# A change to a kernel

A Trainium2 kernel in Tile. Each change is traced through the code before it is run; then its result is given, and at the end why.

## The inputs

From the reference program:

~~~python
D_MODEL = 1024
BATCH = 1
SEQ = 512
DEPTH = 2
N_MIXERS = 2
N_RWKV_LAYERS = (DEPTH + 1) // 2
N_DSA_LAYERS = DEPTH // 2
N_META = 16
D_FF = 2816
NORM_EPS = 1e-6
HEAD_DIM = 64
ROPE_DIM = HEAD_DIM // 4
ROPE_THETA = 500000.0
RWKV_HEADS = D_MODEL // HEAD_DIM
D_DECAY_LORA = 64
D_AAA_LORA = 64
D_GATE_LORA = 160
RWKV_LN_EPS = 64e-5
ATT_HEADS = D_MODEL // HEAD_DIM
ATT_KV_HEADS = 4
ATT_GROUP = ATT_HEADS // ATT_KV_HEADS
IDX_HEADS = 8
IDX_DIM = 64
TOPK_MAX = 256
Q_BLOCK = 128
ATT_Q_W = ATT_HEADS * HEAD_DIM
ATT_KV_W = ATT_KV_HEADS * HEAD_DIM
IDX_Q_W = IDX_HEADS * IDX_DIM
ATT_SPLITS = (ATT_Q_W, ATT_Q_W + ATT_KV_W, ATT_Q_W + 2 * ATT_KV_W,
              ATT_Q_W + 2 * ATT_KV_W + IDX_Q_W, ATT_Q_W + 2 * ATT_KV_W + IDX_Q_W + IDX_DIM)
ATT_IN_W = ATT_Q_W + 2 * ATT_KV_W + IDX_Q_W + IDX_DIM + IDX_HEADS
kernel_name = "hybrid_rwkv7_dsa_macaron"
_drawn_inputs = setup_inputs
def setup_inputs(seed: int = 0) -> dict:
    key = jax.random.key(seed)
    ks = jax.random.split(key, 32)
    f32 = jnp.float32
    def nrm(k, shape, scale):
        return jax.random.normal(k, shape, f32) * scale
    D = D_MODEL
    A = N_RWKV_LAYERS
    S = N_DSA_LAYERS
    return {
        "x": nrm(ks[0], (BATCH, SEQ, D), 1.0),
        "meta": nrm(ks[1], (N_META, D), 1.0),
        "norm_g": 1.0 + nrm(ks[2], (DEPTH, 3, D), 0.02),
        "ffn_w_in": nrm(ks[3], (DEPTH, 2, D, 2 * D_FF), D ** -0.5),
        "ffn_w_out": nrm(ks[4], (DEPTH, 2, D_FF, D), D_FF ** -0.5),
        "rk_mix": jax.random.uniform(ks[5], (A, 6, D), f32),
        "rk_w_r": nrm(ks[6], (A, D, D), D ** -0.5),
        "rk_w_k": nrm(ks[7], (A, D, D), D ** -0.5),
        "rk_w_v": nrm(ks[8], (A, D, D), D ** -0.5),
        "rk_w_o": nrm(ks[9], (A, D, D), D ** -0.5),
        "rk_w0": -0.6 + nrm(ks[10], (A, D), 0.3),
        "rk_w1": nrm(ks[11], (A, D, D_DECAY_LORA), D ** -0.5),
        "rk_w2": nrm(ks[12], (A, D_DECAY_LORA, D), 0.1 * D_DECAY_LORA ** -0.5),
        "rk_a0": nrm(ks[13], (A, D), 0.1),
        "rk_a1": nrm(ks[14], (A, D, D_AAA_LORA), D ** -0.5),
        "rk_a2": nrm(ks[15], (A, D_AAA_LORA, D), 0.1 * D_AAA_LORA ** -0.5),
        "rk_g1": nrm(ks[16], (A, D, D_GATE_LORA), D ** -0.5),
        "rk_g2": nrm(ks[17], (A, D_GATE_LORA, D), D_GATE_LORA ** -0.5),
        "rk_k_k": 0.85 + nrm(ks[18], (A, D), 0.05),
        "rk_k_a": 1.0 + nrm(ks[19], (A, D), 0.05),
        "rk_r_k": nrm(ks[20], (A, RWKV_HEADS, HEAD_DIM), 0.1),
        "rk_lnx_g": 1.0 + nrm(ks[21], (A, D), 0.02),
        "rk_lnx_b": nrm(ks[22], (A, D), 0.02),
        "at_w_in": nrm(ks[23], (S, D, ATT_IN_W), D ** -0.5),
        "at_q_g": 1.0 + nrm(ks[24], (S, HEAD_DIM), 0.02),
        "at_k_g": 1.0 + nrm(ks[25], (S, HEAD_DIM), 0.02),
        "at_w_o": nrm(ks[26], (S, ATT_Q_W, D), ATT_Q_W ** -0.5),
    }
def setup_inputs(seed=0):
    import zlib
    import numpy as np
    out = dict(_drawn_inputs(seed))
    spreads = {}
    factors = {'rk_w1': 5.015,
     'rk_w2': 4.946,
     'rk_k_k': 5.362,
     'rk_lnx_g': 3.678,
     'rk_lnx_b': 3.611,
     'at_q_g': 8.0,
     'at_k_g': 8.0}
    for name, (base, spread) in spreads.items():
        noise = np.random.default_rng([zlib.crc32(name.encode()), seed]).standard_normal(out[name].shape)
        drawn = base * np.exp(spread * noise) if base else spread * noise
        out[name] = __import__('jax').numpy.asarray(drawn.astype(out[name].dtype))
    for name, factor in factors.items():
        out[name] = (out[name] * factor).astype(out[name].dtype)
    return out
~~~

## The kernel

This version passes the check below. Parts that the changes do not touch are left out, as marked.

~~~python
import math
from contextlib import ExitStack
import numpy as np
import concourse.bass as bass
import concourse.tile as tile
from concourse import mybir
from concourse._compat import with_exitstack
F32 = mybir.dt.float32
F32R = mybir.dt.float32r
I32 = mybir.dt.int32
AF = mybir.ActivationFunctionType
OP = mybir.AluOpType
AX = mybir.AxisListType
D = 1024
DT = 8
T = 528
NMETA = 16
FF = 2816
FT = 22
# ... lines 20 to 33 stand in the diff
OKA, HW0, HA0 = 152, 160, 168
# ... lines 35 to 55 stand in the diff
    wa2 = [("wa2", m) for m in range(DT)]
    s = [("d", "wk", d) for d in range(DT)]
    for m in range(3, DT):
        for half in range(2):
            s.append(("m", "wk", m, half))
            s += [lora.pop(0) for _ in range(2) if lora]
    for key, at in (("wv", (2, 6, 11, 12, 13, 14, 15)), ("wr", (1,))):
        for d in range(DT):
            s.append(("d", key, d))
# ... lines 65 to 70 left out
def proj_blocks():
    out = []
    for kind, *a in proj_steps():
# ... lines 74 to 81 left out
        elif kind == "g1":
            out += [blk("g1", a[0], m) for m in range(2)]
    return out
def out_blocks():
    s = [blk("g2", k, m) for m in range(DT) for k in range(2)]
    return s + [blk("wo", d, m) for m in range(DT) for d in range(DT)]
def idx_blocks():
    return [("idx", d, g * 292, (g + 1) * 292) for g in range(2) for d in range(DT)]
def kvq_blocks():
# ... lines 91 to 99 stand in the diff
    units, width = [], 0
    for name, *args in stages:
        for piece in f[name](*args):
            w = piece[3] - piece[2]
            if not units or width + w > 1024:
                units.append([])
                width = 0
            units[-1].append((piece, width))
            width += w
    return units
def unit_width(u):
# ... lines 111 to 136 stand in the diff
        while self.nhi <= min(last, n - 1):
            while self.nraw < min(self.nlo + self.raw_bufs, n):
                self._load(self.nraw)
                self.nraw += 1
            r = self.raw[self.nhi]
            hi = self.pool.tile([128, 1024], F32R, name="whi", bufs=self.bufs)
            self.nc.scalar.activation(hi[:, :r.shape[1]], r, AF.Copy)
            self.hi[self.nhi] = hi
            self.nhi += 1
    def split(self, last):
        while self.nlo <= min(last, len(self.units) - 1):
            self.round(self.nlo)
            r = self.raw.pop(self.nlo)
            w = r.shape[1]
            lo = self.pool.tile([128, 1024], F32R, name="wlo", bufs=self.bufs)
            self.nc.vector.tensor_sub(lo[:, :w], r, self.hi[self.nlo][:, :w].bitcast(F32))
            self.lo[self.nlo] = lo
            self.nlo += 1
    def prefetch(self):
        if self.pos < len(self.flat):
            self.split(self.flat[self.pos][0] + self.ahead)
    def take(self, piece):
# ... lines 159 to 166 stand in the diff
class Lag:
    def __init__(self):
        self.queue = []
    def later(self, ticks, f):
        self.queue.append([ticks, f])
    def tick(self):
        now, keep = [], []
        for e in self.queue:
            e[0] -= 1
            (now if e[0] <= 0 else keep).append(e)
        self.queue = keep
        for _, f in now:
            f()
    def flush(self):
        while self.queue:
            self.tick()
class Split:
    def __init__(self, pool, n, r, name, bufs=1):
        self.t0 = r[0]
        self.hi = pool.tile([128, n, r[1] - r[0]], F32R, name=name + "_hi", bufs=bufs)
        self.lo = pool.tile([128, n, r[1] - r[0]], F32R, name=name + "_lo", bufs=bufs)
    def at(self, k, r):
        s = slice(r[0] - self.t0, r[1] - self.t0)
        return self.hi[:, k, s], self.lo[:, k, s]
# ... lines 191 to 208 left out
    return np.concatenate([np.asarray(c[k], np.float32) for k, _ in CST], 1)
@with_exitstack
def trunk(ctx, tc, wall, units, h0, vec, cstd, gqk, out, stop=None, pace=(1.0, 1.0, 1.0, 1.0, 1.0)):
    nc = tc.nc
    consts = ctx.enter_context(tc.tile_pool(name="consts", bufs=1))
    wpool = ctx.enter_context(tc.tile_pool(name="wpool", bufs=1))
    work = ctx.enter_context(tc.tile_pool(name="work", bufs=2))
    psum = ctx.enter_context(tc.tile_pool(name="psum", bufs=1, space=bass.MemoryType.PSUM))
    dram = ctx.enter_context(tc.tile_pool(name="dram", bufs=1, space=bass.MemoryType.DRAM))
# ... lines 218 to 224 stand in the diff
    nc.gpsimd.dma_start(vecs[:, :152], vec)
    cst = {}
    def load_constants(pool, *keys):
        c0 = 0
        for k, w in CST:
            if k in keys:
                cst[k] = pool.tile([128, w], F32, name=k)
                nc.gpsimd.dma_start(cst[k], cstd[:, c0:c0 + w])
            c0 += w
    load_constants(consts, "ident", "bd", "mask", "reset", "hsel")
    ident, bd, mask = cst["ident"], cst["bd"], cst["mask"]
    nc.vector.tensor_scalar(vecs[:, OKA:OKA + 8], vecs[:, KA:KA + 8], -1.0, 1.0, op0=OP.mult, op1=OP.add)
    nc.vector.tensor_scalar(vecs[:, HW0:HW0 + 16], vecs[:, W0:W0 + 16], 0.5, None, op0=OP.mult)
    ones = consts.tile([128, 128], F32, name="ones")
    nc.vector.memset(ones, 1.0 / D)
    small = consts.tile([128, 4], F32, name="small")
    EHALF = math.exp(-0.5)
    for i, v in enumerate((EHALF / 4, -EHALF / 2, EHALF / 2)):
        nc.vector.memset(small[:, i:i + 1], v)
    qtr, nhalf, phalf = (small[:, i:i + 1] for i in range(3))
    scrL = dram.tile([9, 2, 8, CH, CH], F32, name="scrL")
# ... lines 246 to 258 stand in the diff
        nc.tensor.matmul(p, w[0], x[0], start=first, stop=False)
        nc.tensor.matmul(p, w[0], x[1], start=False, stop=False)
        nc.tensor.matmul(p, w[1], x[0], start=False, stop=last)
    def split(hi, lo, src, gp=False):
        nc.scalar.activation(hi, src, AF.Copy)
        if gp:
            nc.gpsimd.tensor_tensor(lo, src, hi.bitcast(F32), op=OP.subtract)
        else:
            nc.vector.tensor_sub(lo, src, hi.bitcast(F32))
    def newton(y, x, it, a):
        nc.vector.tensor_scalar(it, x.bitcast(I32), 1, None, op0=OP.logical_shift_right)
        nc.vector.tensor_scalar(y.bitcast(I32), it, -1.0, 1597463007.0, op0=OP.mult, op1=OP.add)
        for _ in range(3):
            nc.vector.tensor_mul(a, x, y)
            nc.vector.scalar_tensor_tensor(a, a, -0.5, y, op0=OP.mult, op1=OP.mult)
            nc.vector.scalar_tensor_tensor(y, a, 1.5, y, op0=OP.add, op1=OP.mult)
    class Norm:
        def __init__(self, i):
            self.gcol = NG + 8 * i
            self.ss, self.last, self.rstd = {}, {}, {}
        def add(self, d, r, lag=None):
            n = r[1] - r[0]
# ... lines 281 to 287 stand in the diff
                nc.scalar.activation(t[:, :n], hs, AF.Square)
                if 0 < d < DT - 1:
                    add = lambda: nc.vector.tensor_add(self.ss[r][:, :n], self.ss[r][:, :n], t[:, :n])
                    lag.later(1, add) if lag else add()
            lag.later(1, square) if lag else square()
        def stat(self, r, keep=True):
            if r in self.rstd:
                return
# ... lines 296 to 343 stand in the diff
            nc.scalar.activation(g[:, :n], pg[:, :n], AF.Silu)
# ... lines 345 to 437 stand in the diff
            credit += c * pace
            while bg is not None and credit > 0:
                x = next(bg, "end")
                if x == "end":
                    bg = None
                elif x is None:
                    credit = 0.0
                    break
# ... lines 446 to 451 stand in the diff
                assert x is not None
    def until(g, flag, have):
        while g is not None and flag not in have:
            x = next(g, "end")
            assert x is not None and x != "end"
# ... lines 457 to 466 left out
    def proj(R, norm, sp, core, XB):
        r, n, pad, nch = R.r, R.n, R.pad, R.nch
        hn2 = [core.tile([128, 4, 1 + 288], F32, name="ynat", bufs=2) for _ in range(2)]
        hn = [hn2[d // 4][:, d % 4] for d in range(DT)]
        for i in range(2):
            if pad:
# ... lines 473 to 479 stand in the diff
            x = work.tile([128, 288], F32, name="tb", bufs=4)
            nc.vector.scalar_tensor_tensor(x[:, :n], xx[d // 4][:, d % 4, :n], col(MIX + 8 * i + d),
                                           hn[d][:, 1:1 + n], op0=OP.mult, op1=OP.add)
            hi = sp.tile([128, 288], F32R, name="xm_hi", bufs=XB)
            lo = sp.tile([128, 288], F32R, name="xm_lo", bufs=XB)
            def make():
                split(hi[:, :n], lo[:, :n], x[:, :n], gp=True)
# ... lines 487 to 527 left out
            lf = work.tile([128, 288], F32, name="ta")
# ... lines 529 to 537 left out
            s = work.tile([128, 288], F32, name="ta")[:, :n]
            e = work.tile([128, 288], F32, name="tb", bufs=4)[:, :n]
# ... lines 540 to 565 left out
        ps, dec, pl, pg = {}, {}, None, None
        for kind, *st in proj_steps():
            if kind == "d":
                key, d = st
                if d == 0:
                    ps = {m: bank() for m in range(3)}
# ... lines 572 to 579 left out
            elif kind == "m":
                key, m, half = st
# ... lines 582 to 593 left out
            elif kind == "lora":
                key, d = st
# ... lines 596 to 611 left out
            else:
                d = st[0]
                pg = pg or (bank(), bank())
# ... lines 615 to 624 left out
    def prep(R, core):
        n, nch = R.n, R.nch
        q = 96 if R.pad else 128
        nq = n // q
        expand = core.tile([128, 1024], F32, name="prod")
        nc.sync.dma_start(expand[:16], cstd[:16, CST_EXPAND:])
        def squares(m):
            t = work.tile([128, 288], F32, name="pa" if m % 2 else "pb", bufs=1)[:, :n]
            nc.scalar.activation(chunks(t), R.BKV[:, m, :nch, 1], AF.Square, scale=col(KK + m))
            return t
        pss = bbank()
        pv = pss[:, :nq * 16].rearrange("p (q h) -> p q h", h=16)
# ... lines 637 to 648 stand in the diff
        it = work.tile([128, 3, 16], I32, name="kri", bufs=1)[:q, :nq]
        a2 = work.tile([128, 3, 16], F32, name="kra", bufs=1)[:q, :nq]
        newton(rn, ss, it, a2)
        yield 2500
        prt = bbank()
        for i in range(nq):
            nc.tensor.transpose(prt[:16, i * q:(i + 1) * q], rn[:, i], ident[:q, :q])
        rt = work.tile([128, 288], F32, name="wx", bufs=1)[:16]
# ... lines 657 to 694 left out
        for c0, c1, t0 in parts:
# ... lines 696 to 717 left out
    def scan(R, core, S):
# ... lines 719 to 722 left out
        def tiles():
# ... lines 724 to 735 left out
        nxt = tiles()
# ... lines 737 to 740 left out
        for c in range(R.nch):
            bkn, uv = nxt
            more = c + 1 < R.nch
            ry = bbank("ry")
# ... lines 745 to 756 left out
            if more:
                nxt = tiles()
# ... lines 759 to 776 left out
            s3 = sp_.rearrange("p (m i) -> p m i", i=64)
# ... lines 778 to 837 left out
        for m0 in range(0, DT, 4):
# ... lines 839 to 860 left out
    def outproj(R, sp, nxt):
# ... lines 862 to 867 left out
        for m in range(DT):
# ... lines 869 to 872 left out
            t = work.tile([128, 288], F32, name="ta")
# ... lines 874 to 877 left out
            split(hi[:, :n], lo[:, :n], t[:, :n])
            xs[m] = (hi[:, :n], lo[:, :n])
            yield 2 * 339
        for m in range(DT):
            p = bank()
            for d in range(DT):
                mm3(p[:, :n], W.take(blk("wo", d, m)), xs[d], d == 0, d == DT - 1)
            residual(m, r, p[:, pad:n], 1.0)
# ... lines 886 to 932 stand in the diff
    TOK = [(0, 16), (16, 144), (144, 272), (272, 400), (400, 528)]
    load_constants(at, "causal", "cos", "sin")
    gb = at.tile([128, 2, 64], F32, name="gb")
    nc.gpsimd.dma_start(gb, gqk.rearrange("(o a) b -> o a b", o=1).broadcast_to([128, 2, 64]))
    kT = at.tile([128, 4, T], F32, name="kT")
    V = at.tile([128, 5, 256], F32, name="V")
    kiT = at.tile([128, T], F32, name="kiT")
    qiT = [at.tile([128, 4, 128], F32, name=f"qiT{i}") for i in range(4)]
    wi = at.tile([128, 4, 8], F32, name="wi")
    qT = {}
    have = set()
    def rope(x, nh, k, i):
        xv = x.rearrange("p (h e) -> p h e", e=64)[:k, :, 0:16].rearrange("p h (a e) -> p h a e", e=8)
        cs_, sn = (cst[q][:k, None, 8 * i:8 * i + 8].unsqueeze(1).to_broadcast([k, nh, 2, 8])
                   for q in ("cos", "sin"))
        t = work.tile([128, 288], F32, name="pa", bufs=1)
        tv = t.rearrange("p (q h a e) -> p q h a e", q=2, a=2, e=8)
        tc_, ts = (tv[:k, q, :nh] for q in range(2))
        nc.vector.tensor_tensor(tc_, xv, cs_, op=OP.mult)
# ... lines 952 to 980 stand in the diff
        kc = 512 if i else 0
        rope(q[:, 0:kc + 64], kc // 64 + 1, k, i)
        nc.vector.tensor_copy(q[:k, kc + 64:kc + 128], q[:k, kc:kc + 64])
        yield 2500
        p = bbank()
        nc.tensor.transpose(p[:, :k], q[:k, kc:kc + 128], ident[:k, :k])
        nc.scalar.activation(kiT[:, TOK[i][0]:TOK[i][1]], p[:, :k], AF.Copy)
        if i:
            p = bbank()
            pv = p.rearrange("p (m t) -> p m t", t=128)
            for m in range(4):
                nc.tensor.transpose(pv[:, m], q[:, 128 * m:128 * m + 128], ident)
            nc.scalar.activation(qiT[i - 1], pv, AF.Copy)
        yield 800
# ... lines 995 to 997 left out
    def select(i):
# ... lines 999 to 1016 left out
        for t in range(TOPK // 8):
            src = sc if t == 0 else wk
# ... lines 1019 to 1026 left out
    def qknorm(dst, p, k, nh, which):
# ... lines 1028 to 1030 left out
        ss, rs, tt = (st[:k, j, :nh] for j in range(3))
        sq = at.tile([128, 512], F32, name="qsq", bufs=1)
        v3 = lambda ap: ap.rearrange("p (h e) -> p h e", e=64)
        nc.scalar.activation(sq[:k, :w_], p, AF.Square)
        nc.vector.tensor_reduce(ss, v3(sq[:k, :w_]), axis=AX.X, op=OP.add)
        nc.vector.tensor_scalar(ss, ss, 1.0 / 64, EPS, op0=OP.mult, op1=OP.add)
        newton(rs, ss, it, tt)
        nc.vector.tensor_tensor(v3(dst), v3(p), rs.unsqueeze(2).to_broadcast([k, nh, 64]), op=OP.mult)
        nc.vector.tensor_tensor(v3(dst), v3(dst), gb[:k, which:which + 1].to_broadcast([k, nh, 64]), op=OP.mult)
    todo = []
    def flush():
        for f in todo:
# ... lines 1043 to 1059 stand in the diff
            nc.scalar.activation(qT[i][:, 4 * (g - 1):4 * g], pv, AF.Copy)
            if g == 2:
                have.add(("q", i))
        for g in range(3):
            tl = [i for i in toks if i or g == 0]
            ps = {i: bank() for i in tl}
            for d in range(DT):
# ... lines 1067 to 1073 stand in the diff
                yield 650 * len(tl)
# ... lines 1075 to 1086 stand in the diff
                    qknorm(x, ps[i], k, 8, 0)
                    rope(x, 8, k, i)
                    todo.append(lambda i=i, g=g, x=x: heads_q(i, g, x))
                yield 1000
    def attend(i, XO):
# ... lines 1092 to 1094 left out
        on = at.tile([128, 16, 64], F32, name="on", bufs=1)
        sm = at.tile([128, 2, 8], F32, name="sm", bufs=1)
        pr, pt, po = {}, {}, {}
        def logits(hh):
# ... lines 1099 to 1102 left out
            for j, (s0, s1) in enumerate(sg):
                p = bbank()
                nc.tensor.matmul(p[:, :s1 - s0], qT[i][half, c], kT[half, g, s0:s1], start=True, stop=True)
                nc.vector.tensor_tensor_reduce(out=lg[:, s0:s1], in0=p[:, :s1 - s0], in1=b[:, s0:s1],
                                               scale=1.0, scalar=-3e38, op0=OP.add, op1=OP.max,
# ... lines 1108 to 1164 left out
    def ao(XO, r, nxt):
        for m in range(DT):
            p = bank()
            for d in range(DT):
                mm3(p[:, :256], W.take(blk("ao", d, m)), XO.at(d, r), d == 0, d == DT - 1)
            residual(m, r, p[:, :256], 1.0)
            nxt.add(m, r)
            yield 8 * 339
    def chain(*gs):
        for g in gs:
            yield from g
# ... lines 1176 to 1208 stand in the diff
        return a.reshape(-1, DT, 128).transpose(2, 0, 1).reshape(128, -1)
    def pad(a, rows, width, c0=0):
        z = np.zeros((rows, width), np.float32)
        z[:a.shape[0], c0:c0 + a.shape[1]] = a
        return z
    mats = {}
# ... lines 1215 to 1234 left out
def kernel(**inputs):
    import concourse.bacc as bacc
    from concourse.bass_utils import run_bass_kernel_spmd
    arrays, mats = lay_out(inputs)
    units = plan()
# ... lines 1240 to 1248 left out
~~~

## The check

Each version is built for the chip and then run in the instruction-level simulator with its race detector on. The run must end, and the outputs must be finite and agree with the reference within bounds. A version can fail by a data race, a semaphore race, a deadlock, NaN or inf, wrong values, a read of memory that it has not written, or a refusal by the build. The simulator fills memory that was never written with NaN and refuses most reads of bytes that still belong to an earlier tile. Tile gives a tile its slot at its first write; tiles of one tag take their slots in the order in which the code first writes them, while other ready work may be reordered; a deadlock over slots is found when the kernel is built.

## Change 1, to the kernel above

~~~diff
--- before.py
+++ after.py
@@ -20,14 +20,13 @@
 NTOK = 512
 A = (0, 272)
 B = (272, 528)
-AB = (A, B)
 QA = (16, 272)
 QB = (272, 528)
 EPS = 1e-6
 BIG = 1e30
 TOPK = 128
 CH = 32
-GROUPS1 = ((0, 6), (6, 12), (12, 18), (18, 22))
+GROUPS = ((0, 6), (6, 12), (12, 18), (18, 22))
 IDX_W = 584
 KVQ_W = 512
 NG, MIX, W0, A0, KK, KA, RK, LNG, LNB = 0, 48, 96, 104, 112, 120, 128, 136, 144
@@ -35,21 +34,20 @@
 NVEC = 176
 def blk(key, k, m):
     return (key, k, m * 128, (m + 1) * 128)
-def ffn_blocks(l, j, both):
+def ffn_blocks(l, j, groups=(0, 4)):
     win, wout = f"win{l}{j}", f"wout{l}{j}"
-    nhead = 2 if both else 4
     out = []
-    for g, (f0, f1) in enumerate(GROUPS1):
+    for g in range(*groups):
+        f0, f1 = GROUPS[g]
         tiles = []
         for f in range(f0, f1):
             tiles += [f, FT + f]
         if g == 0:
-            out += [blk(win, d, m) for d in range(DT) for m in tiles[:nhead]]
-            tiles = tiles[nhead:]
+            out += [blk(win, d, m) for d in range(DT) for m in tiles[:4]]
+            tiles = tiles[4:]
         out += [blk(win, d, m) for m in tiles for d in range(DT)]
-        pair = 0 if both and g == len(GROUPS1) - 1 else 2
-        out += [blk(wout, f, m) for f in range(f0, f1) for m in range(pair)]
-        out += [blk(wout, f, m) for m in range(pair, DT) for f in range(f0, f1)]
+        out += [blk(wout, f, m) for f in range(f0, f1) for m in range(2)]
+        out += [blk(wout, f, m) for m in range(2, DT) for f in range(f0, f1)]
     return out
 def proj_steps():
     lora = [("lora", key, d) for key in ("lw", "la") for d in range(DT)]
@@ -91,9 +89,9 @@
     return [("kvq", d, g * KVQ_W, (g + 1) * KVQ_W) for g in range(3) for d in range(DT)]
 def ao_blocks():
     return [blk("ao", d, m) for m in range(DT) for d in range(DT)]
-STAGES = (("ffn", 0, 0, False), ("proj",), ("ffn", 0, 0, False), ("out",), ("proj",), ("ffn", 0, 1, False),
-          ("out",), ("ffn", 0, 1, False), ("ffn", 1, 0, True), ("idx",), ("kvq",), ("kvq",),
-          ("ao",), ("ffn", 1, 1, False), ("ao",), ("ffn", 1, 1, False))
+STAGES = (("ffn", 0, 0), ("proj",), ("ffn", 0, 0), ("out",), ("proj",), ("ffn", 0, 1), ("out",), ("ffn", 1, 0),
+          ("ffn", 0, 1), ("idx",), ("kvq",), ("ffn", 1, 0), ("ao",), ("idx",), ("kvq",),
+          ("ffn", 1, 1, (0, 3)), ("ao",), ("ffn", 1, 1, (3, 4)), ("ffn", 1, 1))
 def plan(stages=STAGES):
     f = {"ffn": ffn_blocks, "proj": proj_blocks, "out": out_blocks, "idx": idx_blocks, "kvq": kvq_blocks,
          "ao": ao_blocks}
@@ -111,26 +109,27 @@
     (_, _, c0, c1), at = u[-1]
     return at + c1 - c0
 def pack(units, mats):
-    wall = np.empty((128, sum(unit_width(u) for u in units)), np.float32)
-    c = 0
+    wall, c = np.empty(128 * sum(unit_width(u) for u in units), np.float32), 0
     for u in units:
+        w = unit_width(u)
+        t = wall[c:c + 128 * w].reshape(128, w)
         for (key, k, c0, c1), at in u:
-            wall[:, c + at:c + at + c1 - c0] = mats[key][k * 128:(k + 1) * 128, c0:c1]
-        c += unit_width(u)
+            t[:, at:at + c1 - c0] = mats[key][k * 128:(k + 1) * 128, c0:c1]
+        c += 128 * w
     return wall
 class Weights:
     def __init__(self, nc, pool, wall, units, raw_bufs, bufs, ahead):
         self.nc, self.pool, self.wall, self.units = nc, pool, wall, units
         self.raw_bufs, self.bufs, self.ahead = raw_bufs, bufs, ahead
         self.flat = [(u, p) for u, unit in enumerate(units) for p in unit]
-        self.cols = np.concatenate([[0], np.cumsum([unit_width(u) for u in units])])
+        self.start = 128 * np.concatenate([[0], np.cumsum([unit_width(u) for u in units])])
         self.pos = self.nraw = self.nhi = self.nlo = 0
         self.raw, self.hi, self.lo = {}, {}, {}
     def _load(self, u):
         n = unit_width(self.units[u])
         r = self.pool.tile([128, 1024], F32, name="wraw", bufs=self.raw_bufs)
-        c0 = int(self.cols[u])
-        self.nc.sync.dma_start(r[:, :n], self.wall[:, c0:c0 + n])
+        c0 = int(self.start[u])
+        self.nc.sync.dma_start(r[:, :n], self.wall[c0:c0 + 128 * n].rearrange("(p n) -> p n", n=n))
         self.raw[u] = r[:, :n]
     def round(self, last):
         n = len(self.units)
@@ -159,8 +158,8 @@
         u, (p, at) = self.flat[self.pos]
         assert p == piece, (self.pos, p, piece)
         self.split(u + self.ahead)
-        if self.ahead == 2 and at >= 512:
-            self.round(u + 3)
+        if at >= 512:
+            self.round(u + self.ahead + 1)
         self.pos += 1
         s = slice(at, at + piece[3] - piece[2])
         return self.hi[u][:, s], self.lo[u][:, s]
@@ -218,7 +217,7 @@
     ctx.enter_context(tc.manual_schedule())
     W = Weights(nc, wpool, wall, units, raw_bufs=3, bufs=4, ahead=2)
     h = consts.tile([128, DT, T], F32, name="h")
-    for r in AB:
+    for r in (A, B):
         for d in range(0, DT, 4):
             nc.scalar.dma_start(h[:, d:d + 4, r[0]:r[1]], h0[:, d:d + 4, r[0]:r[1]])
     vecs = consts.tile([128, NVEC], F32, name="vecs")
@@ -246,13 +245,8 @@
     scrT = dram.tile([9, 2, 8, CH, CH], F32, name="scrT")
     def col(c):
         return vecs[:, c:c + 1]
-    state = {"wide": False, "n": 0}
     def bank():
-        tag = "acc"
-        if state["wide"]:
-            tag = ("acc", "acc", "acc", "acc", "bg", "bg", "bg", "ry")[state["n"] % 8]
-            state["n"] += 1
-        return psum.tile([128, 512], F32, name=tag, bufs={"acc": 4, "bg": 3, "ry": 1}[tag])
+        return psum.tile([128, 512], F32, name="acc", bufs=4)
     def bbank(tag="bg"):
         return psum.tile([128, 512], F32, name=tag, bufs={"bg": 3, "ry": 1}[tag])
     def mm3(p, w, x, first, last):
@@ -281,7 +275,7 @@
             hs = h[:, d, r[0]:r[1]]
             def square():
                 if d == 0 or d == DT - 1:
-                    t = work.tile([128, 272], F32, name="rstd" if d else "ss", bufs=3 if d else 2)
+                    t = work.tile([128, 272], F32, name="last" if d else "ss", bufs=2)
                     (self.last if d else self.ss)[r] = t
                 else:
                     t = work.tile([128, 272], F32, name="sq", bufs=1)
@@ -296,48 +290,52 @@
             n = r[1] - r[0]
             q = 68 if n == 272 else 128
             nq = n // q
-            p = bank()
-            for j in range(nq):
-                t = slice(j * q, j * q + q)
-                nc.tensor.matmul(p[:q, j:j + 1], self.ss[r][:, t], ones[:, 0:1], start=True, stop=True)
-            for j in range(nq):
-                t = slice(j * q, j * q + q)
-                nc.tensor.matmul(p[:q, 4 + j:5 + j], self.last[r][:, t], ones[:, 0:1], start=True, stop=True)
+            p = bbank()
+            for src, c in ((self.ss[r], 0), (self.last[r], 4)):
+                for j in range(nq):
+                    nc.tensor.matmul(p[:q, c + j:c + j + 1], src[:, j * q:j * q + q], ones[:, 0:1],
+                                     start=True, stop=True)
             st = work.tile([128, 3, 4], F32, name="nst", bufs=1)
             it = work.tile([128, 4], I32, name="nsti", bufs=1)
             x, y, a = (st[:q, j, :nq] for j in range(3))
             nc.vector.tensor_scalar(x, p[:q, :nq], EPS, None, op0=OP.add)
             nc.vector.tensor_add(x, x, p[:q, 4:4 + nq])
             newton(y, x, it[:q, :nq], a)
+            def spread():
+                p = bbank()
+                for j in range(nq):
+                    nc.tensor.matmul(p[:, j * q:j * q + q], y[:, j:j + 1].to_broadcast([q, 128]), ident[:q, :q],
+                                     start=True, stop=True)
+                self.rstd[r] = p
+                if keep:
+                    self.rstd[r] = work.tile([128, 272], F32, name="rstd", bufs=2)
+                    nc.scalar.activation(self.rstd[r][:, :n], p[:, :n], AF.Copy)
+            if keep:
+                return spread
             W.prefetch()
-            p = bank()
-            for j in range(nq):
-                nc.tensor.matmul(p[:, j * q:j * q + q], y[:, j:j + 1].to_broadcast([q, 128]), ident[:q, :q],
-                                 start=True, stop=True)
-            self.rstd[r] = p
-            if keep:
-                self.rstd[r] = work.tile([128, 272], F32, name="rstd", bufs=3)
-                nc.scalar.activation(self.rstd[r][:, :n], p[:, :n], AF.Copy)
+            spread()
         def apply(self, d, r, dst):
             n = r[1] - r[0]
             nc.vector.scalar_tensor_tensor(dst, h[:, d, r[0]:r[1]], col(self.gcol + d), self.rstd[r][:, :n],
                                            op0=OP.mult, op1=OP.mult)
-        def to(self, X, r, gp=False):
+        def to(self, X, r):
             self.stat(r, keep=False)
             n = r[1] - r[0]
-            for d in range(DT):
-                t = work.tile([128, 288], F32, name="ta")
-                self.apply(d, r, t[:, :n])
-                split(*X.at(d, r), t[:, :n])
+            ts = {}
+            for d in range(DT + 1):
+                if d < DT:
+                    ts[d] = work.tile([128, 288], F32, name="tb", bufs=4)
+                    self.apply(d, r, ts[d][:, :n])
+                if d:
+                    split(*X.at(d - 1, r), ts[d - 1][:, :n])
     def residual(m, r, p, c):
         s = slice(*r)
         nc.vector.scalar_tensor_tensor(h[:, m, s], p, c, h[:, m, s], op0=OP.mult, op1=OP.add)
-    def ffn(l, j, ranges, X, HID, nxt, prior=None, done=None, mid=None):
+    def ffn(l, j, r, X, HID, nxt=None, done=None, groups=(0, 4)):
         win, wout = f"win{l}{j}", f"wout{l}{j}"
-        ln = {r: r[1] - r[0] for r in ranges}
+        n = r[1] - r[0]
         lag = Lag()
-        def gate_up(pg, pu, f, r):
-            n = ln[r]
+        def gate_up(pg, pu, f):
             g = work.tile([128, 288], F32, name="ta")
             t = work.tile([128, 288], F32, name="tb", bufs=4)
             hi, lo = HID.at(f, r)
@@ -345,93 +343,57 @@
             lag.later(1, lambda: nc.vector.tensor_mul(t[:, :n], g[:, :n], pu[:, :n]))
             lag.later(2, lambda: nc.scalar.activation(hi, t[:, :n], AF.Copy))
             lag.later(3, lambda: nc.vector.tensor_sub(lo, t[:, :n], hi.bitcast(F32)))
-        both = len(ranges) == 2
-        cost = 4 * 339 * len(ranges)
-        def finish(m, r, p, last):
-            residual(m, r, p[:, :ln[r]], 0.5)
+        def finish(m, p, last):
+            residual(m, r, p[:, :n], 0.5)
             if last and nxt:
                 nxt.add(m, r, lag)
             if last and done:
                 done(m, r)
-        for g, (f0, f1) in enumerate(GROUPS1):
+        cost = 4 * 339
+        for g in range(*groups):
+            f0, f1 = GROUPS[g]
             fs = list(range(f0, f1))
             if g == 0:
-                k = 1 if both else 2
-                tiles = [m for f in fs[:k] for m in (f, FT + f)]
-                ws = {}
-                for ri, r in enumerate(ranges):
-                    ps = [bank() for _ in tiles]
+                tiles = [m for f in (0, 1) for m in (f, FT + f)]
+                ps = [bank() for _ in tiles]
+                for d in range(DT):
+                    for m, p in zip(tiles, ps):
+                        mm3(p[:, :n], W.take(blk(win, d, m)), X.at(d, r), d == 0, d == DT - 1)
+                    yield cost
+                for i in range(2):
+                    gate_up(ps[2 * i], ps[2 * i + 1], i)
+                fs = fs[2:]
+            for f in fs:
+                ps = []
+                for m in (f, FT + f):
+                    ps.append(bank())
                     for d in range(DT):
-                        for m, p in zip(tiles, ps):
-                            if ri == 0:
-                                ws[d, m] = W.take(blk(win, d, m))
-                            mm3(p[:, :ln[r]], ws[d, m], X.at(d, r), d == 0, d == DT - 1)
-                        if ri == 0 and d == 2 and prior:
-                            prior()
-                        lag.tick()
-                        yield len(tiles) * 339
-                    for i in range(k):
-                        gate_up(ps[2 * i], ps[2 * i + 1], i, r)
-                fs = fs[k:]
-            for f in fs:
-                ps = {}
-                for part in (0, 1):
-                    m = part * FT + f
-                    for r in ranges:
-                        ps[part, r] = bank()
-                    for d in range(DT):
-                        w = W.take(blk(win, d, m))
-                        for r in ranges:
-                            mm3(ps[part, r][:, :ln[r]], w, X.at(d, r), d == 0, d == DT - 1)
+                        mm3(ps[-1][:, :n], W.take(blk(win, d, m)), X.at(d, r), d == 0, d == DT - 1)
                         if d % 4 == 3:
                             lag.tick()
                             yield cost
-                for r in ranges:
-                    gate_up(ps[0, r], ps[1, r], f - f0, r)
-            last = g == len(GROUPS1) - 1
-            if not (last and both):
-                ps = {(m, r): bank() for m in range(2) for r in ranges}
+                gate_up(*ps, f - f0)
+            last = g == len(GROUPS) - 1
+            ps = [bank() for m in range(2)]
+            for f in range(f0, f1):
+                if f == f1 - 1:
+                    lag.flush()
+                for m in range(2):
+                    mm3(ps[m][:, :n], W.take(blk(wout, f, m)), HID.at(f - f0, r), f == f0, f == f1 - 1)
+                if f % 2:
+                    lag.tick()
+                    yield cost
+            for m in range(2):
+                lag.later(1, lambda m=m, p=ps[m]: finish(m, p, last))
+            for m in range(2, DT):
+                p = bank()
                 for f in range(f0, f1):
-                    if f == f1 - 1:
-                        lag.flush()
-                    for m in range(2):
-                        w = W.take(blk(wout, f, m))
-                        for r in ranges:
-                            mm3(ps[m, r][:, :ln[r]], w, HID.at(f - f0, r), f == f0, f == f1 - 1)
-                    if f % 2:
+                    mm3(p[:, :n], W.take(blk(wout, f, m)), HID.at(f - f0, r), f == f0, f == f1 - 1)
+                    if f == f0 + 2:
                         lag.tick()
                         yield cost
-                for (m, r), p in ps.items():
-                    lag.later(1, lambda m=m, r=r, p=p: finish(m, r, p, last))
-                for m in range(2, DT):
-                    ps = {r: bank() for r in ranges}
-                    for f in range(f0, f1):
-                        w = W.take(blk(wout, f, m))
-                        for r in ranges:
-                            mm3(ps[r][:, :ln[r]], w, HID.at(f - f0, r), f == f0, f == f1 - 1)
-                        if f == f0 + 2:
-                            lag.tick()
-                            yield cost
-                    for r, p in ps.items():
-                        lag.later(1, lambda m=m, r=r, p=p: finish(m, r, p, last))
-                if last:
-                    lag.flush()
-            else:
-                lag.flush()
-                for m0 in (0, 4):
-                    ws = {}
-                    for ri, r in enumerate(ranges):
-                        for m in range(m0, m0 + 4):
-                            p = bank()
-                            for f in range(f0, f1):
-                                if ri == 0:
-                                    ws[f, m] = W.take(blk(wout, f, m))
-                                mm3(p[:, :ln[r]], ws[f, m], HID.at(f - f0, r), f == f0, f == f1 - 1)
-                            residual(m, r, p[:, :ln[r]], 0.5)
-                            nxt.add(m, r)
-                            yield 339 * (f1 - f0)
-                            if mid and m == 5 and ri:
-                                mid()
+                lag.later(1, lambda m=m, p=p: finish(m, p, last))
+        lag.flush()
     def run(main, bg=None, pace=1.0):
         credit = 0.0
         for c in main:
@@ -446,6 +408,13 @@
                 else:
                     credit -= x
         return bg
+    def early(main, norm, r, at=3):
+        for i, c in enumerate(main):
+            if i == at:
+                spread = norm.stat(r)
+            if i == at + 4:
+                spread()
+            yield c
     def drain(g):
         if g is not None:
             for x in g:
@@ -473,7 +442,10 @@
                 nc.gpsimd.memset(hn2[i][:, :, 0:1 + pad], 0.0)
             else:
                 nc.vector.tensor_copy(hn2[i][:, :, 0:1], hnlast[:, 4 * i:4 * i + 4])
-        norm.stat(r)
+        if r not in norm.rstd:
+            spread = norm.stat(r)
+            W.prefetch()
+            spread()
         xx = [core.tile([128, 4, 288], F32, name="bu", bufs=2) for _ in range(2)]
         xm, late = {}, []
         def mix(i, d):
@@ -637,12 +609,12 @@
         t = squares(0)
         for m in range(DT):
             nxt = squares(m + 1) if m < DT - 1 else None
-            yield 1000
+            yield 1000 if m else 7000
             for i in range(nq):
                 nc.tensor.matmul(pv[:q, i, 2 * m:2 * m + 2], t[:, i * q:(i + 1) * q], cst["hsel"],
                                  start=True, stop=True)
             t = nxt
-        yield 500
+        yield 1500
         ss = work.tile([128, 3, 16], F32, name="kss", bufs=1)[:q, :nq]
         rn = work.tile([128, 3, 16], F32, name="krn", bufs=1)[:q, :nq]
         nc.vector.tensor_scalar(ss, pv[:q], 1e-24, None, op0=OP.max)
@@ -886,47 +858,38 @@
             nxt.add(m, r)
             yield 8 * 339
     norms = [Norm(i) for i in range(6)]
-    for r in AB:
+    for r in (A, B):
         for d in range(DT):
             norms[0].add(d, r)
-    def ffn_stage(l, j, r, nxt, name, bg=None, pace=1.0, done=None, X=None):
+    def ffn_stage(l, j, r, nxt, name, bg=None, pace=1.0, other=None):
         with tc.tile_pool(name=name, bufs=1) as sp:
-            X = X or Split(sp, DT, r, "x")
+            X = Split(sp, DT, r, "x")
             HID = Split(sp, 6, r, "hid")
             norms[3 * l + 2 * j].to(X, r)
-            return run(ffn(l, j, (r,), X, HID, nxt, done=done), bg, pace)
+            main = ffn(l, j, r, X, HID, nxt)
+            return run(early(main, *other) if other else main, bg, pace)
     with tc.tile_pool(name="core", bufs=1) as core:
         S = core.tile([128, DT, 64], F32, name="S")
         nc.gpsimd.memset(S, 0.0)
         RA, RB = Range(A), Range(B)
-        ffn_stage(0, 0, A, norms[1], "f00a")
+        ffn_stage(0, 0, A, norms[1], "f00a", other=(norms[0], B))
         bgA = core_gen(RA, core, S)
         with tc.tile_pool(name="pA", bufs=1) as sp:
             bgA = run(proj(RA, norms[1], sp, core, 12), bgA, pace[0])
         bgA = ffn_stage(0, 0, B, norms[1], "f00b", bgA, pace[1])
         drain(bgA)
         with tc.tile_pool(name="oA", bufs=1) as sp:
-            run(outproj(RA, sp, norms[2]))
+            run(early(outproj(RA, sp, norms[2]), norms[1], B))
         bgB = core_gen(RB, core, S)
         with tc.tile_pool(name="pB", bufs=1) as sp:
-            bgB = run(proj(RB, norms[1], sp, core, 12), bgB, pace[0])
+            bgB = run(early(proj(RB, norms[1], sp, core, 12), norms[2], A), bgB, pace[0])
         bgB = ffn_stage(0, 1, A, norms[3], "f01a", bgB, pace[1])
         drain(bgB)
         with tc.tile_pool(name="oB", bufs=1) as sp:
-            run(outproj(RB, sp, norms[2]))
-        ffn_stage(0, 1, B, norms[3], "f01b")
+            run(early(outproj(RB, sp, norms[2]), norms[3], A))
+    ffn_stage(1, 0, A, norms[4], "f10a", other=(norms[2], B))
+    ffn_stage(0, 1, B, norms[3], "f01b", other=(norms[4], A))
     if stop == "l0":
-        nc.sync.dma_start(out, h[:, :, 16:])
-        return
-    state["wide"] = True
-    with tc.tile_pool(name="f10", bufs=1) as sp:
-        X = Split(sp, DT, (0, T), "x")
-        HID = Split(sp, 6, (0, T), "hid")
-        norms[3].to(X, A)
-        W.ahead = 1
-        run(ffn(1, 0, AB, X, HID, norms[4], prior=lambda: norms[3].to(X, B), mid=lambda: norms[4].stat(A)))
-        W.ahead = 2
-    if stop == "f1":
         nc.sync.dma_start(out, h[:, :, 16:])
         return
     at = ctx.enter_context(tc.tile_pool(name="at", bufs=1))
@@ -952,29 +915,29 @@
         nc.vector.tensor_tensor(ts, xv, sn, op=OP.mult)
         nc.vector.tensor_sub(xv[:, :, 0], tc_[:, :, 0], ts[:, :, 1])
         nc.vector.tensor_add(xv[:, :, 1], tc_[:, :, 1], ts[:, :, 0])
-    def idx(X, QI):
+    def idx(X, QI, toks):
         for g in range(2):
-            ps = [bank() for _ in range(4 + g)]
+            tl = [i for i in toks if i or g]
+            ps = {i: bank() for i in tl}
             for d in range(DT):
                 w = W.take(("idx", d, g * 292, (g + 1) * 292))
-                for i in range(5 if g else 4):
-                    tok = TOK[i + 1] if i < 4 else TOK[0]
-                    k = tok[1] - tok[0]
-                    xh, xl = X[i > 1 if i < 4 else 0].at(d, tok)
-                    wh, wl = (w[0], w[1]) if i < 4 else (w[0][:, 220:292], w[1][:, 220:292])
-                    o = ps[i][:k, :292] if i < 4 else ps[i][:k, :72]
+                for i in tl:
+                    k = TOK[i][1] - TOK[i][0]
+                    xh, xl = X.at(d, TOK[i])
+                    wh, wl = (w[0], w[1]) if i else (w[0][:, 220:292], w[1][:, 220:292])
+                    o = ps[i][:k, :292 if i else 72]
                     nc.tensor.matmul(o, xh, wh, start=d == 0, stop=False)
                     nc.tensor.matmul(o, xl, wh, start=False, stop=False)
                     nc.tensor.matmul(o, xh, wl, start=False, stop=d == DT - 1)
-                yield 1500
-            for i in range(4):
-                if g == 0:
-                    nc.scalar.activation(QI[i + 1][:, 0:292], ps[i][:, :292], AF.Copy)
+                yield 400 * len(tl)
+            for i in tl:
+                if not i:
+                    nc.scalar.activation(QI[i][:16, 0:64], ps[i][:16, 0:64], AF.Copy)
+                elif g == 0:
+                    nc.scalar.activation(QI[i][:, 0:292], ps[i][:, :292], AF.Copy)
                 else:
-                    nc.scalar.activation(QI[i + 1][:, 292:576], ps[i][:, 0:284], AF.Copy)
-                    nc.scalar.activation(wi[:, i], ps[i][:, 284:292], AF.Copy, scale=8 ** -0.5 * 64 ** -0.5)
-            if g:
-                nc.scalar.activation(QI[0][:16, 0:64], ps[4][:16, 0:64], AF.Copy)
+                    nc.scalar.activation(QI[i][:, 292:576], ps[i][:, 0:284], AF.Copy)
+                    nc.scalar.activation(wi[:, i - 1], ps[i][:, 284:292], AF.Copy, scale=8 ** -0.5 * 64 ** -0.5)
     def idx_heads(i, QI):
         k = TOK[i][1] - TOK[i][0]
         q = QI[i]
@@ -1043,17 +1006,14 @@
             f()
         todo.clear()
     def kvq(X, toks):
-        def heads_k(i, k, x):
-            kd = at.tile([128, 4, 2, 64], F32, name="qsq", bufs=1)
-            nc.vector.tensor_copy(kd[:k], x[:k, 0:256].rearrange("p (h e) -> p h e", e=64)[:, :, None, :]
-                                  .to_broadcast([k, 4, 2, 64]))
-            p = bank()
+        def heads_k(i, k, kd):
+            p = bbank()
             pv = p.rearrange("p (m t) -> p m t", t=128)
             for m in range(4):
                 nc.tensor.transpose(pv[:, m, :k], kd[:k, m].rearrange("p a e -> p (a e)"), ident[:k, :k])
             nc.scalar.activation(kT[:, :, TOK[i][0]:TOK[i][1]], pv[:, :, :k], AF.Copy)
         def heads_q(i, g, x):
-            p = bank()
+            p = bbank()
             pv = p.rearrange("p (m t) -> p m t", t=128)
             for m in range(4):
                 nc.tensor.transpose(pv[:, m], x[:, 128 * m:128 * m + 128], ident)
@@ -1067,7 +1027,7 @@
                 w = W.take(("kvq", d, g * KVQ_W, (g + 1) * KVQ_W))
                 for i in tl:
                     k = TOK[i][1] - TOK[i][0]
-                    xh, xl = X[i > 2].at(d, TOK[i])
+                    xh, xl = X.at(d, TOK[i])
                     nc.tensor.matmul(ps[i][:k], xh, w[0], start=d == 0, stop=False)
                     nc.tensor.matmul(ps[i][:k], xl, w[0], start=False, stop=False)
                     nc.tensor.matmul(ps[i][:k], xh, w[1], start=False, stop=d == DT - 1)
@@ -1075,12 +1035,15 @@
             flush()
             for i in tl:
                 k = TOK[i][1] - TOK[i][0]
-                x = at.tile([128, 512], F32, name="qk", bufs=3)
+                x = at.tile([128, 512], F32, name="qk" if g else "on", bufs=3 if g else 1)
                 if g == 0:
                     nc.scalar.activation(V[:k, i], ps[i][:k, 256:512], AF.Copy)
                     qknorm(x[:k, 0:256], ps[i][:k, 0:256], k, 4, 1)
                     rope(x[:, 0:256], 4, k, i)
-                    todo.append(lambda i=i, k=k, x=x: heads_k(i, k, x))
+                    kd = at.tile([128, 4, 2, 64], F32, name="qk", bufs=3)
+                    nc.vector.tensor_copy(kd[:k], x[:k, 0:256].rearrange("p (h e) -> p h e", e=64)[:, :, None, :]
+                                          .to_broadcast([k, 4, 2, 64]))
+                    todo.append(lambda i=i, k=k, kd=kd: heads_k(i, k, kd))
                 else:
                     if g == 1:
                         qT[i] = at.tile([128, DT, 128], F32, name=f"qT{i}")
@@ -1176,33 +1139,49 @@
     def write(m, r):
         if m % 2:
             nc.sync.dma_start(out[:, m - 1:m + 1, r[0] - 16:r[1] - 16], h[:, m - 1:m + 1, r[0]:r[1]])
-    sp = ctx.enter_context(tc.tile_pool(name="xq", bufs=1))
-    X = []
-    for r, name in ((A, "xa"), (B, "xb")):
-        X.append(Split(sp, DT, r, name))
-        norms[4].to(X[-1], r)
+    xq = ctx.enter_context(tc.tile_pool(name="xq", bufs=1))
+    hid = ctx.enter_context(tc.tile_pool(name="hid", bufs=1))
     XO = {}
     def attend_range(q, i, name):
         while ("q", i + 1) not in have:
             yield None
-        XO[q] = Split(sp, DT, q, name)
+        XO[q] = Split(xq, DT, q, name)
         yield from attend(i, XO[q])
         yield from attend(i + 1, XO[q])
-    with tc.tile_pool(name="qi", bufs=1) as qp:
-        QI = [qp.tile([128, 640 if i else 128], F32, name=f"QI{i}") for i in range(5)]
-        run(idx(X, QI))
-        state["wide"] = False
-        bg = chain(*(idx_heads(i, QI) for i in range(5)), select(0), select(1), attend_range(QA, 1, "xa"),
-                   select(2), select(3), attend_range(QB, 3, "xb"))
-        bg = run(kvq(X, (0, 1, 2)), bg, pace[2])
-    bg = run(kvq(X, (3, 4)), bg, pace[3])
-    flush()
-    until(bg, ("o", 2), have)
-    run(ao(XO[QA], QA, norms[5]), bg, pace[4])
-    bg = ffn_stage(1, 1, QA, None, "f11a", bg, pace[4], done=write, X=Split(sp, DT, QA, "xa"))
+    def late(main, n=2):
+        for i, c in enumerate(main):
+            if i == n:
+                flush()
+            yield c
+    XA = Split(xq, DT, A, "xa")
+    norms[4].to(XA, A)
+    t = xq.tile([128, 3, 640], F32, name="xb_hi")
+    QI = {(1, 2, 0)[i]: t[:, i] for i in range(3)}
+    run(early(idx(XA, QI, (0, 1, 2)), norms[3], B))
+    bg = chain(*(idx_heads(i, QI) for i in (0, 1, 2)), select(0), select(1), attend_range(QA, 1, "xa"))
+    bg = run(kvq(XA, (0, 1, 2)), bg, pace[2])
+    XB = Split(xq, DT, B, "xb")
+    norms[3].to(XB, B)
+    bg = run(late(ffn(1, 0, B, XB, Split(hid, 6, B, "hid"), norms[4])), bg, pace[3])
+    drain(bg)
+    run(early(ao(XO[QA], QA, norms[5]), norms[4], B))
+    XB = Split(xq, DT, B, "xb")
+    norms[4].to(XB, B)
+    t = xq.tile([128, 2, 640], F32, name="xa_hi")
+    QI = {3 + i: t[:, i] for i in range(2)}
+    run(early(idx(XB, QI, (3, 4)), norms[5], QA))
+    bg = chain(idx_heads(3, QI), idx_heads(4, QI), select(2), select(3), attend_range(QB, 3, "xb"))
+    bg = run(kvq(XB, (3, 4)), bg, pace[2])
+    XA = Split(xq, DT, QA, "xa")
+    norms[5].to(XA, QA)
+    HID = Split(hid, 6, QA, "hid")
+    bg = run(late(ffn(1, 1, QA, XA, HID, None, groups=(0, 3))), bg, pace[4])
     drain(bg)
     run(ao(XO[QB], QB, norms[5]))
-    ffn_stage(1, 1, QB, None, "f11b", done=write, X=Split(sp, DT, QB, "xb"))
+    run(early(ffn(1, 1, QA, XA, HID, None, done=write, groups=(3, 4)), norms[5], QB, 1))
+    XB = Split(xq, DT, QB, "xb")
+    norms[5].to(XB, QB)
+    run(ffn(1, 1, QB, XB, Split(hid, 6, QB, "hid"), None, done=write))
 def lay_out(i):
     f = {k: np.asarray(v) for k, v in i.items()}
     def cols(a):
~~~

### Trace

1. Hunks in order.
 - Constants: `AB` goes, `GROUPS1` becomes `GROUPS`.
 - `ffn_blocks`: takes a group range, loses `both`.
 - `STAGES`: new order. Layer-1 work on A starts early, and ffn 1,1 on QA is cut into (0,3) and (3,4).
 - `pack`, `_load`: `wall` becomes flat, one contiguous [128, w] block per unit.
 - `take`: `round(u + ahead + 1)`.
 - `bank`: only tag acc, 4 slots.
 - `Norm`: `last` gets its own tag (2), rstd goes from 3 to 2 slots, `stat` uses bg banks and returns `spread`. `to` uses tb.
 - `ffn`: one range, a group range, and a flush at the end.
 - `early`: `stat` at one trip, `spread` four trips later.
 - `prep`: yields only.
 - `idx`, `kvq`: one Split and a token list. Heads use bg banks, K duplicates live in qk, g = 0 uses tag on.
 - Tail: pools xq and hid, QI laid over `xb_hi` or `xa_hi`.

2. Weight order. The calls are f00 A, proj, f00 B, out, proj, f01 A, out, f10 A, f01 B, idx, kvq, ffn10 B, ao, idx, kvq, ffn11(0,3), ao, ffn11(3,4), ffn11. `STAGES` lists exactly these. Inside an ffn, the g = 0 head takes d outer over [0, 22, 1, 23], then m outer over d, then wout f by 2, then m from 2. `ffn_blocks` emits the same. With groups (3,4) both sides take f = 18..21. `assert p == piece` holds.

3. Flat wall. In `pack`, `wall[c:c+128*w].reshape(128, w)` is a view of a contiguous slice, so writes through `t` land. Row p starts at c + p*w. `_load` reads `"(p n) -> p n", n=n` at `128*cumsum`. Unit 0 starts at 0 and unit 1 at 128*w0 on both sides. The DRAM declaration is in left-out lines.

4. Weight slots. `take` of u with at ≥ 512 rounds u+3 while u..u+2 are live: four whi tiles, four slots, and all of u-1 was read earlier in program order. Raw tiles reach nlo+2, where nlo = u+3, so raw[u+3] exists. `W.prefetch` reaches pos+2 only.

5. acc banks in ffn. The head fills 4. `gate_up` emits both Silu reads at once, freeing ps[0] and ps[2]. The next f takes one bank, its tick at d = 3 emits both muls, and the second tile then finds a slot. At the wout pair, the last f's pg is free and pu pends: 1 + 2 banks. `if f == f1 - 1: lag.flush()` writes the last HID lo before its matmul. Group 3: the flush is at f = 21, and HID index 2 (f = 20) was settled by f = 21's four ticks. For m ≥ 2 one finish pends per new bank. It fits.

6. sq, one slot, with the lagged adds. In one tick `square(m)` runs before `finish(m+1)`, so add(m) is queued before square(m+1). Order in the next tick: add, then square. The slot is read before it is rewritten, in the final flush too, since `flush` repeats `tick`.

7. ss, last and rstd with 2 slots each. ss: n0A and n0B are live at the start; n0A is read in `to`, n0B at trip 3 of f00a, and n1A starts at the end of that stage. n1B is read at trip 3 of outproj A, whose first eight yields come before any `add`. In `ao(QA)`, n5QA is live beside n4B, which is read at trip 3: two. rstd: n0B and n1A overlap, n1B then takes a finished slot, and n1B is used up in proj B before n2A is written. After that n3A, n2B, n4A, n3B, n4B, n5QA and n5QB are each used up before the second next one. Two suffice.

8. Is `spread` always reached, and is y intact? Generators under `early` yield at least 8 times (idx gives 16, ao 8 with indices 3 and 7). The last use has at = 1, and trip 5 is within group 3's first 16 yields. No other `stat` comes between, so nst with one slot keeps y. `to` then finds `r in self.rstd`. Every r is new to its Norm at that point, so `stat` does not return None.

9. bg banks. Can main ask for one while the background holds three across a yield? `early` runs beside a background only in proj B, at trips 3 and 7, when the projections that the core needs are hardly begun; the core's waits are in left-out lines. The other `early` stages run with none. In `kvq`, `heads_k` and `heads_q` ask for one bank at a time while idx_heads or select is in progress. The printed idx_heads holds no bank over a yield; select's bank lines are left out. attend cannot have begun, because its gate is `("q", i + 1)`, added by the same flush. This stays a small open risk.

10. Data order across ranges. ffn10 A needs n3A, added in f01a and finished in oB. n4A is added in f10a and its stat is in f01b. n3B is added in f01b and read in idx. n4B comes from ffn10 B and n5 from ao. Each producer precedes its reader.

11. xq slots. XA (`xa`) is read by idx and kvq, and XO[QA] reuses it only after `("q", 2)`. That is added in `late`'s flush at trip 2 of ffn10 B, after kvq. QI over `xb_hi` is 3*640 = 1920 of 2048 floats. XB's first write follows kvq, so idx_heads 0..2 must have been emitted by then. kvq yields 8*1950 + 3000 + 2*(8*1300 + 2000) = 43400, while three idx_heads print 3300 each. At a pace near 1 they finish.

12. Second half. XO[QA] is read by ao, then QI = `xa_hi` (1280 floats), then XA for QA after kvq(3,4). kvq yields 3*(10400 + 2000) = 37200 against two idx_heads. XB is last read in kvq, XO[QB] replaces it after `("q", 4)`, and ao(QB) reads it before the last XB. The QA tiles of `xa` and hid survive from groups (0,3) to (3,4), with no write of those tags between. No cycle.

13. idx and kvq operands. A: g = 0 uses tokens 1 and 2; g = 1 adds token 0 with w columns 220:292, 72 wide. `QI[0]` gets 0:64 on 16 rows; idx_heads(0) ropes 0:64 and copies into 64:128, so its transpose reads written bytes only. Widths 292 + 284 = 576 = kc + 64. kvq g = 0: three kd fill qk's 3 slots and are flushed before g = 1's x. Tag on has 1 slot: x's last read is the kd copy, and attend's `on` comes later or is already drained. PSUM is read by ScalarE and VectorE with one PSUM tensor each, which the Trainium skill's PSUM page allows.

14. Do unwritten keys leak? select(0) and select(1) now run with kiT filled only to 272, where before all 528 were filled. In the version before, attend on QA could run before kvq(3,4) had its keys in kT, so its segments are causal, and b only has to cover them. The width of select's scores is left out. If it read full T it would read memory that it has not written; a causal width is the natural reading.

15. Partial ffn11 QA: X is built before any residual. Groups 0..2 add 0.5*p, group 3 adds the rest, and `done` fires only with `last`. The write at odd m follows both residuals. It is right.

16. Space: `last` 2 + rstd 2 against rstd 3 adds 1088 bytes. The tail holds xq 33792 + hid 12288, as the old f11a did. The total cannot be formed.

17. Weighing: slots, order and indices close. The riskiest new access is QI laid over `xb_hi`, closed by kvq's yields outrunning idx_heads before `norms[3].to(XB, B)`. What remains open is select's unseen key width and its bank holding. The forecast is a pass.

Verdict before the run: it passes the check (chance of passing: 82 in 100).

### Result

The version passed the check.

## Why change 1 passed

A near version deadlocked:

~~~text
DeadlockException: Deadlock detected!
Tile xb_hi_18776 (needed by I-18868, InstActivation from kernel.py::938) is waiting for a slot of tag 'xb_hi' (without tag= or offset=, a tile's tag is its name) of pool 'xq' (bufs=1); all of that tag's slots are held by xb_hi_18775.
Tile wraw_18905 (needed by I-18906, InstDMACopy from kernel.py::132) is waiting for a slot of tag 'wraw' (without tag= or offset=, a tile's tag is its name) of pool 'wpool' (bufs=3); all of that tag's slots are held by wraw_18794, wraw_18838, wraw_18872.
If the tiles on a line above must be live at the same time, raise bufs= for their tag or give some of them another tag.
[cut]
~~~

From that version to this one (the hunks that bear on the fault; one other is left out):

~~~diff
--- before.py
+++ after.py
@@ -1156,111 +1155,32 @@
             yield c
     XA = Split(xq, DT, A, "xa")
-    if stop == 's1':
-        nc.sync.dma_start(out, h[:, :, 16:])
-        return
     norms[4].to(XA, A)
-    if stop == 's2':
-        nc.sync.dma_start(out, h[:, :, 16:])
-        return
-    QI = dict(zip((1, 2, 0), (xq.tile([128, 3, 640], F32, name="xb_hi")[:, i] for i in range(3))))
-    if stop == 's3':
-        nc.sync.dma_start(out, h[:, :, 16:])
-        return
+    t = xq.tile([128, 3, 640], F32, name="xb_hi")
+    QI = {(1, 2, 0)[i]: t[:, i] for i in range(3)}
     run(early(idx(XA, QI, (0, 1, 2)), norms[3], B))
-    if stop == 's4':
-        nc.sync.dma_start(out, h[:, :, 16:])
-        return
     bg = chain(*(idx_heads(i, QI) for i in (0, 1, 2)), select(0), select(1), attend_range(QA, 1, "xa"))
-    if stop == 's5':
-        nc.sync.dma_start(out, h[:, :, 16:])
-        return
     bg = run(kvq(XA, (0, 1, 2)), bg, pace[2])
-    if stop == 's6':
-        nc.sync.dma_start(out, h[:, :, 16:])
-        return
     XB = Split(xq, DT, B, "xb")
-    if stop == 's7':
-        nc.sync.dma_start(out, h[:, :, 16:])
-        return
     norms[3].to(XB, B)
-    if stop == 's8':
-        nc.sync.dma_start(out, h[:, :, 16:])
-        return
     bg = run(late(ffn(1, 0, B, XB, Split(hid, 6, B, "hid"), norms[4])), bg, pace[3])
-    if stop == 's9':
-        nc.sync.dma_start(out, h[:, :, 16:])
-        return
     drain(bg)
-    if stop == 's10':
-        nc.sync.dma_start(out, h[:, :, 16:])
-        return
     run(early(ao(XO[QA], QA, norms[5]), norms[4], B))
-    if stop == 's11':
-        nc.sync.dma_start(out, h[:, :, 16:])
-        return
     XB = Split(xq, DT, B, "xb")
-    if stop == 's12':
-        nc.sync.dma_start(out, h[:, :, 16:])
-        return
     norms[4].to(XB, B)
-    if stop == 's13':
-        nc.sync.dma_start(out, h[:, :, 16:])
-        return
-    QI.update(zip((3, 4), (xq.tile([128, 2, 640], F32, name="xa_hi")[:, i] for i in range(2))))
-    if stop == 's14':
-        nc.sync.dma_start(out, h[:, :, 16:])
-        return
+    t = xq.tile([128, 2, 640], F32, name="xa_hi")
+    QI = {3 + i: t[:, i] for i in range(2)}
     run(early(idx(XB, QI, (3, 4)), norms[5], QA))
-    if stop == 's15':
-        nc.sync.dma_start(out, h[:, :, 16:])
-        return
     bg = chain(idx_heads(3, QI), idx_heads(4, QI), select(2), select(3), attend_range(QB, 3, "xb"))
-    if stop == 's16':
-        nc.sync.dma_start(out, h[:, :, 16:])
-        return
     bg = run(kvq(XB, (3, 4)), bg, pace[2])
-    if stop == 's17':
-        nc.sync.dma_start(out, h[:, :, 16:])
-        return
     XA = Split(xq, DT, QA, "xa")
-    if stop == 's18':
-        nc.sync.dma_start(out, h[:, :, 16:])
-        return
     norms[5].to(XA, QA)
-    if stop == 's19':
-        nc.sync.dma_start(out, h[:, :, 16:])
-        return
     HID = Split(hid, 6, QA, "hid")
-    if stop == 's20':
-        nc.sync.dma_start(out, h[:, :, 16:])
-        return
     bg = run(late(ffn(1, 1, QA, XA, HID, None, groups=(0, 3))), bg, pace[4])
-    if stop == 's21':
-        nc.sync.dma_start(out, h[:, :, 16:])
-        return
     drain(bg)
-    if stop == 's22':
-        nc.sync.dma_start(out, h[:, :, 16:])
-        return
     run(ao(XO[QB], QB, norms[5]))
-    if stop == 's23':
-        nc.sync.dma_start(out, h[:, :, 16:])
-        return
     run(early(ffn(1, 1, QA, XA, HID, None, done=write, groups=(3, 4)), norms[5], QB, 1))
-    if stop == 's24':
-        nc.sync.dma_start(out, h[:, :, 16:])
-        return
     XB = Split(xq, DT, QB, "xb")
-    if stop == 's25':
-        nc.sync.dma_start(out, h[:, :, 16:])
-        return
     norms[5].to(XB, QB)
-    if stop == 's26':
-        nc.sync.dma_start(out, h[:, :, 16:])
-        return
     run(ffn(1, 1, QB, XB, Split(hid, 6, QB, "hid"), None, done=write))
-    if stop == 's27':
-        nc.sync.dma_start(out, h[:, :, 16:])
-        return
 def lay_out(i):
     f = {k: np.asarray(v) for k, v in i.items()}
~~~

The easy place to break is the `xb_hi` tag of pool `xq`, which has one slot. This version calls `t = xq.tile([128, 3, 640], F32, name="xb_hi")` once and then cuts three views, `t[:, i]`. `QI[1]`, `QI[2]` and `QI[0]` are one tile, so one slot holds all three through `idx` and `idx_heads`.

The near version put the call inside the generator: `(xq.tile([128, 3, 640], F32, name="xb_hi")[:, i] for i in range(3))`. Python evaluates it on every trip, so three full tiles are made and one 640-wide strip of each is used. The first holds the slot until `idx_heads`, which comes after all of `idx`. The second needs it at its first activation inside `idx`. The message says this: `xb_hi_18776`, needed by `InstActivation`, waits while `xb_hi_18775` holds the only slot. The `wraw` line is likely a consequence, the weight stream stuck behind the blocked work.

The `xa_hi` line had the same form with two tiles; the printed part of the message does not name it, so its fault is read from the code alone. The rule, one live tile per slot, comes from the message; the number of calls comes from the code. The build gave no program, so nothing reached a chip.

The trace in hindsight. The forecast was right. Steps 11 and 12 decided it: they treat each `QI` group as views inside one tile (1920 of 2048 floats, then 1280) and order its last reader before the next tile of the tag. They never state that a single `xq.tile` call is what makes this fit one slot, which is the point the near version broke. The counts recompute: 43400 and 37200 for the `kvq` yields, 33792 and 12288 bytes, 1088 bytes of growth. One detail of step 5 is false: it says that for m ≥ 2 one finish pends per new bank, but at m = 2 the finishes of both m = 0 and m = 1 still pend, because the next tick comes only at `f == f0 + 2`. That makes three of the four acc banks, so its conclusion holds. Steps 3, 9 and 14 leaned on left-out lines: the DRAM declaration, the core's and `select`'s banks, and the key width. The pass settles the bank doubt at the build and the key-width doubt in the simulator.

To carry over. When several buffers are meant to be views of one tile in a one-slot tag, count how often the `tile()` call itself is evaluated, above all inside a comprehension or generator, and check that their last reader comes before the tag's next tile.
